# A change to a kernel

A Trainium2 kernel in raw Bass for eight cores. Each change is traced through the code before it is run; then its result is given, and at the end why.

## The inputs

From the reference program:

~~~python
D_MODEL = 1024
BATCH = 1
SEQ = 2048
DEPTH = 1
DN_HEADS = 4
DN_HEAD_DIM = 128
DN_WIDTH = DN_HEADS * DN_HEAD_DIM
CONV_WIDTH = 4
CHUNK = 64
DA_HEADS = 4
DA_QK_DIM = 64
DA_V_DIM = 2 * DA_QK_DIM
DA_WIDTH = DA_HEADS * DA_V_DIM
DA_QK_WIDTH = DA_HEADS * 2 * DA_QK_DIM
LAYER_INDEX = 0
LAMBDA_INIT = 0.8 - 0.6 * math.exp(-0.3 * LAYER_INDEX)
Q_BLOCK = 128
EPS = 1e-6
NEG_INF = -1e30
IN_SPLITS = (3 * DN_WIDTH, DN_WIDTH, DN_HEADS, DN_HEADS,
             DA_QK_WIDTH, DA_QK_WIDTH, DA_WIDTH, DA_WIDTH,
             D_MODEL, D_MODEL)
N_IN = sum(IN_SPLITS)
IN_SPLIT_IDX = [int(i) for i in np.cumsum(IN_SPLITS)[:-1]]
kernel_name = "hybrid_gdn_diffattn_gated_merge"
_drawn_inputs = setup_inputs
def setup_inputs(seed: int = 0) -> dict:
    key = jax.random.key(seed)
    ks = jax.random.split(key, 20)
    nrm = lambda k, shape, s: jax.random.normal(k, shape, jnp.float32) * s
    dt = jnp.exp(jax.random.uniform(ks[5], (DN_HEADS,), jnp.float32,
                                    math.log(1e-3), math.log(1e-1)))
    return {
        "x": nrm(ks[0], (BATCH, SEQ, D_MODEL), 1.0),
        "norm_w": 1.0 + nrm(ks[1], (D_MODEL,), 0.02),
        "w_in": nrm(ks[2], (D_MODEL, N_IN), D_MODEL ** -0.5),
        "conv_w": nrm(ks[3], (CONV_WIDTH, 3 * DN_WIDTH), CONV_WIDTH ** -0.5),
        "a_log": jnp.log(jax.random.uniform(ks[4], (DN_HEADS,), jnp.float32, 1.0, 16.0)),
        "dt_bias": dt + jnp.log(-jnp.expm1(-dt)),
        "dn_norm_w": 1.0 + nrm(ks[6], (DN_HEAD_DIM,), 0.02),
        "q_norm_w": 1.0 + nrm(ks[7], (DA_QK_DIM,), 0.02),
        "k_norm_w": 1.0 + nrm(ks[8], (DA_QK_DIM,), 0.02),
        "lambda_q1": nrm(ks[9], (DA_QK_DIM,), 0.1),
        "lambda_k1": nrm(ks[10], (DA_QK_DIM,), 0.1),
        "lambda_q2": nrm(ks[11], (DA_QK_DIM,), 0.1),
        "lambda_k2": nrm(ks[12], (DA_QK_DIM,), 0.1),
        "da_norm_w": 1.0 + nrm(ks[13], (DA_V_DIM,), 0.02),
        "w_out_a": nrm(ks[14], (DN_WIDTH, D_MODEL), DN_WIDTH ** -0.5),
        "w_out_b": nrm(ks[15], (DA_WIDTH, D_MODEL), DA_WIDTH ** -0.5),
        "w_out": nrm(ks[16], (D_MODEL, D_MODEL), D_MODEL ** -0.5),
    }
def setup_inputs(seed=0):
    import zlib
    import numpy as np
    out = dict(_drawn_inputs(seed))
    spreads = {}
    factors = {'norm_w': 3.575,
     'dn_norm_w': 27.694,
     'q_norm_w': 8.0,
     'k_norm_w': 8.0,
     'lambda_q1': 28.768,
     'lambda_k1': 43.231,
     'lambda_k2': 34.456,
     'da_norm_w': 35.109,
     'lambda_q2': 8.0}
    for name, (base, spread) in spreads.items():
        noise = np.random.default_rng([zlib.crc32(name.encode()), seed]).standard_normal(out[name].shape)
        drawn = base * np.exp(spread * noise) if base else spread * noise
        out[name] = __import__('jax').numpy.asarray(drawn.astype(out[name].dtype))
    for name, factor in factors.items():
        out[name] = (out[name] * factor).astype(out[name].dtype)
    return out
~~~

## The kernel

This version passes the check below. Parts that the changes do not touch are left out, as marked.

~~~python
from contextlib import ExitStack
import numpy as np
import concourse.bass as bass
from concourse import mybir
F32 = mybir.dt.float32
F32R = mybir.dt.float32r
BF16 = mybir.dt.bfloat16
ALU = mybir.AluOpType
ACT = mybir.ActivationFunctionType
AX_X = mybir.AxisListType.X
P = 128
CORES = 8
D_MODEL = 1024
SEQ = 2048
OWN = SEQ // CORES
HEADS = 4
HEAD = 128
QK = 64
WIDTH = HEADS * HEAD
KT = D_MODEL // P
TT = SEQ // P
OT = OWN // P
NB = 512
TG = SEQ // NB
EPS = 1e-6
TAPS = 4
LAMBDA_INIT = 0.2
CHAN_RAW = 3
CHAN_FIRST = (WIDTH, 0)
COL_AB = 4 * WIDTH
COL_Q = COL_AB + 2 * HEADS
COL_K = COL_Q + WIDTH
COL_V = COL_K + WIDTH
# ... lines 34 to 37 left out
class Consts:
# ... lines 39 to 43 left out
def phase_constants(nc, k, ins):
    with ExitStack() as ctx:
        s_load = ctx.enter_context(nc.semaphore("const_loaded"))
        s_fill = ctx.enter_context(nc.semaphore("const_filled"))
        s_made = ctx.enter_context(nc.semaphore("const_made"))
# ... lines 49 to 69 left out
            nc.gpsimd.tensor_copy(k.ident_b[:, :], k.ident[:, :]).then_inc(s_made, 1)
            pool.wait_ge(s_made, 3)
        @block.vector
# ... lines 73 to 78 stand in the diff
    def __init__(self, nc, k, ins, ctx, ps):
        self.nc, self.k, self.ins, self.ps = nc, k, ins, ps
        sem = lambda n: ctx.enter_context(nc.semaphore("dc_" + n))
        sb = lambda n, s: ctx.enter_context(nc.sbuf_tensor("dc_" + n, s, F32))
        self.a_log, self.dt_b = sb("a_log", [P, HEADS]), sb("dt_bias", [P, HEADS])
        self.y, self.ab, self.e, self.eb, self.half = (sb(n, [P, HEADS, TT]) for n in ("y", "abs", "e", "eb", "half"))
        self.ones, self.gt = sb("ones", [P, P]), k.gt
        self.s_ld, self.s_v, self.s_a, self.s_mm, self.s_m = (sem(n) for n in ("loaded", "vector_done", "scalar_done", "summed", "masks"))
# ... lines 87 to 89 left out
    def pool_masks(self, pool):
        nc, gt = self.nc, self.gt
        for tile, value in ((self.ones[:, :], 1.0), (gt[:, :], 1.0), (self.half[:, :, :], 0.5)):
            nc.gpsimd.memset(tile, value).then_inc(self.s_m, 1)
        pool.wait_ge(self.s_m, 3)
        nc.gpsimd.affine_select(out=gt[:, :], in_=gt[:, :], compare_op=ALU.is_gt, fill=0.0, base=0,
# ... lines 96 to 99 left out
    def vector(self, dve):
# ... lines 101 to 106 left out
        nc.vector.tensor_scalar(ab[:, :, :], y[:, :, :], -1.0, None, ALU.mult).then_inc(s_v, 1)
# ... lines 108 to 115 left out
        nc.vector.scalar_tensor_tensor(k.g[:, :, :], y[:, :, :], -1.0, self.a_log[:, :, None].to_broadcast([P, HEADS, TT]),
                                       ALU.mult, ALU.mult).then_inc(s_v, 1)
# ... lines 118 to 151 left out
def phase_attn_proj(nc, k, ins, h_hi, h_lo, w_in, q_s, k_s, v_s):
    X_RING = 4
    CB = NB // P
    TB = KT // CB
    PIECE = 2
    PIECES = KT // PIECE
    RING = 4
# ... lines 159 to 162 left out
    V_, K_, Q_ = range(3)
    tiles = [(V_, t) for t in range(TT)] + [(K_, t) for t in range(TT)] + [(Q_, t) for t in range(TT - OT, TT)]
    order = {n: n - TT for n in range(TT, len(tiles))}
    NORMED = len(order)
    first_of = {cat: next(n for n, (c, _) in enumerate(tiles) if c == cat) for cat in (V_, K_, Q_)}
    with ExitStack() as ctx:
        sem = lambda n: ctx.enter_context(nc.semaphore("ap_" + n))
# ... lines 170 to 172 left out
        x_ring = sb("x_ring", [P, X_RING, D_MODEL])
# ... lines 174 to 180 left out
        ps = ctx.enter_context(nc.psum_tensor("ap_ps", [P, RING, NB], F32))
        psT = ctx.enter_context(nc.psum_tensor("ap_psT", [P, 2, NB], F32))
        ps_decay = ctx.enter_context(nc.psum_tensor("ap_ps_decay", [P, 3, TT * HEADS], F32))
        s_w = [sem(f"w{j}_loaded") for j in range(PIECES)]
        s_whi, s_wlo = sem("w_hi_ready"), sem("w_lo_ready")
        s_mm, s_used = sem("projected"), sem("weights_used")
# ... lines 187 to 194 stand in the diff
        k.spent = range(k.first_spent, decay.s_m.num + 1)
        block = ctx.enter_context(nc.Block())
        w_v = w_in.rearrange("(c p) n -> p c n", p=P)
        cols = {K_: COL_K, V_: COL_V, Q_: COL_Q}
# ... lines 199 to 207 left out
        def _(sp):
            def load_w(cat):
                for j in range(PIECES):
                    rows = slice(j * PIECE, (j + 1) * PIECE)
# ... lines 212 to 214 left out
                    if cat == V_:
                        with nc.allow_non_contiguous_dma(reason="8 logit columns, once"):
                            sp.dma_start(w_raw[:, j, :, 0:LOGITS], w_v[:, rows, COL_AB:COL_AB + LOGITS]).then_inc(s_w[j], 16)
                    sp.dma_start(w_raw[:, j, :, at:at + WIDTH], w_v[:, rows, cols[cat]:cols[cat] + WIDTH]).then_inc(s_w[j], 16)
            def load_x(t):
                if t >= X_RING:
                    sp.wait_ge(s_xtr, (t - X_RING + 1) * TB)
                sp.dma_start(x_ring[:, t % X_RING, :], ins["x"][t * P:(t + 1) * P, :]).then_inc(s_x[t % X_RING], 16)
# ... lines 223 to 228 left out
            for n, (cat, t) in enumerate(tiles):
                if cat == V_ and t + X_RING < TT:
                    load_x(t + X_RING)
                if n == TT - X_RING:
                    with nc.allow_non_contiguous_dma(reason="convolution taps, once"):
                        for j in range(TAPS):
                            sp.dma_start(k.taps[:, :, j], k.conv_w[j].rearrange("(c p) -> p c", p=P)).then_inc(s_taps, 16)
# ... lines 236 to 241 left out
                if cat == V_:
                    sp.wait_ge(s_va, n + 1)
                    sp.wait_ge(s_vb, n + 1)
                    sp.dma_start(v_s[t * P:(t + 1) * P, :], v_out[:, n % 2]).then_inc(s_vst[n % 2], 16)
                else:
                    m = order[n]
                    sp.wait_ge(s_lo, m + 1)
                    own = t if cat == K_ else t - (TT - OT)
# ... lines 250 to 259 stand in the diff
            for t in range(TT):
                pool.wait_ge(s_xms, t + 1)
                nc.gpsimd.tensor_tensor(rms[:, t:t + 1], ms[:, t:t + 1], k.minus_half[:, 0:1], ALU.pow).then_inc(s_xrs, 1)
            for n, m in order.items():
# ... lines 264 to 270 left out
        def _(act):
# ... lines 272 to 280 left out
            def hi(n):
                m = order[n]
                act.wait_ge(s_tr, m + 1)
                if m >= 2:
                    act.wait_ge(s_st[m % 2], m // 2 * 32)
# ... lines 286 to 288 left out
            def x_square(t):
                act.wait_ge(s_x[t % X_RING], (t // X_RING + 1) * 16)
                if t:
                    act.wait_ge(s_xsq, t)
                nc.scalar.activation(squares, x_ring[:, t % X_RING, :], ACT.Square, accum_out=ms[:, t:t + 1]).then_inc(s_xsq, 1)
# ... lines 294 to 304 left out
            for n, (cat, t) in enumerate(tiles):
# ... lines 306 to 314 left out
                if cat == V_:
                    if n >= 2:
                        act.wait_ge(s_vst[n % 2], n // 2 * 16)
# ... lines 318 to 333 left out
        def _(dve):
# ... lines 335 to 340 left out
            def lo(n):
# ... lines 342 to 344 left out
                nc.vector.scalar_tensor_tensor(out_lo[:, m % 2], psT[:, m % 2, :].rearrange("p (h t) -> p h t", h=HEADS), w[:, 0:1],
                                               out_hi[:, m % 2].bitcast(F32), ALU.mult, ALU.subtract).then_inc(s_lo, 1)
            def x_mean(t):
                dve.wait_ge(s_xsq, t + 1)
                nc.vector.tensor_scalar(ms[:, t:t + 1], ms[:, t:t + 1], 1.0 / D_MODEL, EPS, ALU.mult, ALU.add).then_inc(s_xms, 1)
            def x_scale(t):
                dve.wait_ge(s_xrs, t + 1)
                nc.vector.tensor_scalar(x_ring[:, t % X_RING, :], x_ring[:, t % X_RING, :], rms[:, t:t + 1], None, ALU.mult).then_inc(s_xn, 1)
# ... lines 353 to 366 left out
            for n, (cat, t) in enumerate(tiles):
# ... lines 368 to 377 left out
                if cat == V_:
                    dve.wait_ge(s_mm, n + 1)
                    if n >= 2:
                        dve.wait_ge(s_vst[n % 2], n // 2 * 16)
                    nc.vector.tensor_copy(v_out[:, n % 2, VH - LOGITS:WIDTH], ps[:, n % 2 * 2 + 1, 0:VH]).then_inc(s_vb, 1)
                else:
# ... lines 384 to 389 left out
                    nc.vector.tensor_scalar(ss[:, m % 2], ss[:, m % 2], 1.0 / QK, EPS, ALU.mult, ALU.add).then_inc(s_ms, 1)
# ... lines 391 to 393 left out
                    nc.vector.tensor_tensor(heads(kn[:, m % 2]), heads(ps[:, n % RING, :]),
                                            rs[:, m % 2, :, None].to_broadcast([P, 2 * HEADS, QK]), ALU.mult).then_inc(s_kn, 1)
# ... lines 396 to 402 left out
        def _(pe):
# ... lines 404 to 421 left out
            for n, (cat, t) in enumerate(tiles):
                rows = slice(t * P, (t + 1) * P)
# ... lines 424 to 454 left out
def phase_chan_proj(nc, k, h_hi, h_lo, w_in, a_s, qa_s, z_s, g_s):
# ... lines 456 to 458 left out
    RAW, RING, ROWS = CHAN_RAW, 2, 4
# ... lines 460 to 470 left out
    for j in range(KV * TG):
        kv = Turn()
        kv.own, kv.no, kv.tile, kv.group, kv.width, kv.lead = False, j, j // TG, j % TG, NB, 0
        kv.new_weights, kv.conv = kv.group == 0, True
        turns.append(kv)
        if j < OWN_TILES:
            own = Turn()
            own.own, own.no, own.tile, own.group, own.width = True, j, j, None, OWN
# ... lines 479 to 481 left out
    tiles, convs, normed, gate_rows, kv_units, own_units = [], [], [], [], [], []
    for u, turn in enumerate(turns):
        turn.at = u
        for there, group in ((turn.new_weights, tiles), (turn.conv, convs), (turn.conv and (turn.own or turn.tile < HEADS), normed),
                             (not turn.conv, gate_rows), (not turn.own, kv_units), (turn.own, own_units)):
            if there:
                group.append(turn)
    number = lambda group, turn: group.index(turn)
    tap_tile = lambda turn: turn.tile if turn.own else turn.tile + HEADS
    with ExitStack() as ctx:
        sem = lambda n: ctx.enter_context(nc.semaphore("cp_" + n))
# ... lines 493 to 498 left out
        row = sb("row", [P, ROWS, OWN])
# ... lines 500 to 503 left out
        ps = ctx.enter_context(nc.psum_tensor("cp_ps", [P, BANKS * NB], F32))
        ps_own = ctx.enter_context(nc.psum_tensor("cp_ps_own", [P, OWN_BANKS, NB], F32))
        psT = ctx.enter_context(nc.psum_tensor("cp_psT", [P, 2, NB], F32))
        s_w = k.s_chan
        s_whi, s_wlo, s_mm = sem("w_hi_ready"), sem("w_lo_ready"), sem("projected")
# ... lines 509 to 515 stand in the diff
        tile_no = {(t.own, t.tile): p for p, t in enumerate(tiles)}
        def bank(turn, back=0, start=0):
            at = turn.lead - back + start
            if turn.own:
# ... lines 520 to 524 left out
        def _(sp):
# ... lines 526 to 534 left out
            for u in range(len(turns) + LAG + 1):
# ... lines 536 to 541 left out
                if done.conv:
                    v = number(convs, done)
                    sp.wait_ge(s_out, v + 1)
                    dst = qa_s[done.tile] if done.own else a_s[done.tile, done.group * NB:(done.group + 1) * NB, :]
                    sp.dma_start(dst.rearrange("(b p) d -> p b d", p=P), out_t[:, v % 2, 0:done.width // P]).then_inc(s_st[v % 2], 16)
                else:
# ... lines 548 to 557 stand in the diff
                pool.wait_ge(s_ms, m + 1)
                if m >= 2:
                    pool.wait_ge(s_out, number(convs, normed[m - 2]) + 1)
                b = turn.width // P
# ... lines 562 to 564 left out
        def _(act):
            def split_w(turn):
                p = tile_no[turn.own, turn.tile]
                act.wait_ge(s_w[p % RAW], (p // RAW + 1) * 16)
                kind = own_units if turn.own else kv_units
# ... lines 570 to 573 left out
            def start_taps(turn):
                v = number(convs, turn)
# ... lines 576 to 578 left out
                nc.scalar.activation(acc[:, v % 2, 0:turn.width], bank(turn), ACT.Copy,
                                     scale=taps[:, tap_tile(turn), TAPS - 1:TAPS]).then_inc(s_tap3, 1)
            def activate(turn):
                v = number(convs, turn)
# ... lines 583 to 586 left out
            def square(turn):
                v, m = number(convs, turn), number(normed, turn)
# ... lines 589 to 592 left out
            def gate(turn):
                r = number(gate_rows, turn)
                act.wait_ge(s_mm, turn.at + 1)
                if r >= ROWS:
                    act.wait_ge(s_str[r % ROWS], r // ROWS * 16)
                if r < KV:
                    nc.scalar.activation(row[:, r % ROWS], bank(turn), ACT.Silu).then_inc(s_row, 1)
                else:
                    nc.scalar.activation(row[:, r % ROWS], bank(turn), ACT.Tanh, scale=0.5).then_inc(s_tanh, 1)
# ... lines 602 to 607 stand in the diff
                    split_w(tile)
                if turn and turn.conv:
                    start_taps(turn)
# ... lines 611 to 617 left out
        def _(dve):
# ... lines 619 to 623 left out
            def add_taps(turn):
                v = number(convs, turn)
                dve.wait_ge(s_tap3, v + 1)
                for i in range(HALO):
# ... lines 628 to 630 left out
                    start = back if turn.group == 0 else 0
                    part = acc[:, v % 2, start:turn.width]
                    nc.vector.scalar_tensor_tensor(part, bank(turn, back, start), taps[:, tap_tile(turn), TAPS - 1 - back:TAPS - back],
                                                   part, ALU.mult, ALU.add).then_inc(s_conv, 1)
            def norm_scale(turn):
                m, b = number(normed, turn), turn.width // P
# ... lines 637 to 642 left out
                nc.vector.tensor_scalar(ss[:, m % 2, 0:b], ss[:, m % 2, 0:b], EPS, float(HEAD) if turn.own else 1.0,
                                        ALU.add, ALU.mult).then_inc(s_ms, 1)
            def write_out(turn):
                v, b = number(convs, turn), turn.width // P
                src = psT[:, v % 2, 0:turn.width].rearrange("p (b d) -> p b d", d=HEAD)
                if v >= 2:
                    dve.wait_ge(s_st[v % 2], v // 2 * 16)
                if turn in normed:
# ... lines 651 to 653 left out
                    if not turn.own:
                        factor = key_rs[:, m % 2, 0:b]
                        nc.vector.tensor_tensor(factor, rs[:, m % 2, 0:b], k.sqrt_beta[:, turn.tile, turn.group * b:(turn.group + 1) * b],
                                                ALU.mult).then_inc(s_krs, 1)
# ... lines 658 to 661 left out
                nc.vector.tensor_tensor(out_t[:, v % 2, 0:b], src, factor[:, :, None].to_broadcast([P, b, HEAD]), ALU.mult).then_inc(s_out, 1)
            def gate(turn):
                r = number(gate_rows, turn)
                dve.wait_ge(s_tanh, r - KV + 1)
                nc.vector.tensor_scalar(row[:, r % ROWS], row[:, r % ROWS], 1.0, 0.5, ALU.add, ALU.mult).then_inc(s_row, 1)
# ... lines 667 to 682 left out
        def _(pe):
            def project(turn):
                if turn.new_weights:
                    pe.wait_ge(s_wlo, tile_no[turn.own, turn.tile] + 1)
                if turn.own and turn.no >= OWN_BANKS:
                    old = own_units[turn.no - OWN_BANKS]
                    if old.conv:
                        pe.wait_ge(s_conv, (number(convs, old) + 1) * HALO)
                    elif number(gate_rows, old) < KV:
                        pe.wait_ge(s_row, number(gate_rows, old) + 1)
                    else:
                        pe.wait_ge(s_tanh, number(gate_rows, old) - KV + 1)
                if not turn.own and turn.no >= BANKS:
                    old = kv_units[turn.no - BANKS + (turn.group != TG - 1)]
                    pe.wait_ge(s_conv, (number(convs, old) + 1) * HALO)
# ... lines 698 to 720 left out
class Steps:
    def __init__(self, names):
        self.names = names
        self.per_pass = len(names)
    def after(self, passes, name):
        return passes * self.per_pass + self.names.index(name) + 1
def phase_delta(nc, k, ins, a_s, qa_s, z_s, o_s, q_s, k_s, v_s):
    Q = NB // P
    PASSES, LAST = TG, TG - 1
    GROUPS = 2
    PER = PASSES // GROUPS
    OWN0 = Q - OT
    STREAMS = range(HEADS)
# ... lines 734 to 739 left out
    EARLY = PER * Q
    AT_ONCE = 9
    SHARE = -(-(STEPS - AT_ONCE) // EARLY)
    upto = lambda n, i=HEADS - 1: n * HEADS + i + 1
    group = lambda n: n // PER
    span = lambda n, i=None: slice(n % PER * PK, (n % PER + 1) * PK) if i is None else slice(n % PER * PK + i * Q, n % PER * PK + (i + 1) * Q)
    at = lambda t, i: t // Q % PER * PK + i * Q + t % Q
    own = lambda t: t >= TT - OT
    with ExitStack() as ctx:
        sem = lambda n: ctx.enter_context(nc.semaphore("dl_" + n))
        sb = lambda n, s, d=F32: ctx.enter_context(nc.sbuf_tensor("dl_" + n, s, d))
        gt, not_up_b = k.gt, k.not_up_b
        dnw = sb("dnw", [P, 1])
        neg_eg = sb("neg_eg", [P, HEADS, TT])
        K, KT_ = sb("K", [P, PASSES, HEADS, Q, P]), sb("KT", [P, PASSES, HEADS, Q, P])
        V = sb("V", [P, PER, HEADS, Q, P])
# ... lines 756 to 761 left out
        Lg = sb("Lg", [P, HEADS, Q, P])
        T6 = Lg[:, :, :, :].rearrange("p h q t -> p (h q t)").rearrange("p (n f) -> p n f", n=PER)
        bias_in = Lg[:, :, :, :].rearrange("p h q t -> p (h q t)")
        S, vn = sb("S", [P, HEADS, P]), sb("vn", [P, HEADS, P])
        DI = sb("DI", [P, HEADS, OT, P])
        ss, rr = sb("ss", [P, HEADS, OT]), sb("rr", [P, HEADS, OT])
# ... lines 768 to 772 left out
        on, oz = eighth(K, 1, 0), eighth(K, 1, 1)
        hi, lo = eighth(KT_, 1, 0), eighth(KT_, 1, 1)
        psA = [ctx.enter_context(nc.psum_tensor(f"dl_psA{i}", [P, NB], F32)) for i in STREAMS]
        psB = [ctx.enter_context(nc.psum_tensor(f"dl_psB{i}", [P, NB], F32)) for i in STREAMS]
        ps = lambda n: (psB, psA)[n % 2]
# ... lines 778 to 783 stand in the diff
        s_place = sem("blocks_placed")
        s_t5, s_t5c, s_y5, s_y5c = sem("level5_first"), sem("level5_first_copied"), sem("level5"), sem("level5_copied")
        s_t6, s_t6c, s_y6, s_y6c = sem("level6_first"), sem("level6_first_copied"), sem("level6"), sem("level6_copied")
        s_kd, s_qd = sem("keys_decayed"), sem("queries_decayed")
# ... lines 788 to 792 left out
        rows = lambda ap, n=Q: ap[:, None, :].to_broadcast([P, n, P])
        cols = lambda ap, n=Q: ap[:, :, None].to_broadcast([P, n, P])
# ... lines 795 to 804 left out
        def _(sp):
            def load_k(n):
                for i in STREAMS:
                    sp.dma_start(K[:, n, i], a_s[i, n * NB:(n + 1) * NB, :].rearrange("(q p) d -> p q d", p=P)).then_inc(s_k[n], 16)
            def load_v(n):
                if n >= PER:
# ... lines 811 to 824 stand in the diff
                sp.dma_start(flat(Z[:, i]), z_s[i]).then_inc(s_q, 16)
            load_v(2)
            sp.wait_ge(s_pv, EARLY * HEADS)
# ... lines 828 to 832 left out
            early.load_values(sp, v_s, 0, early.values[:, :, :])
            for i in STREAMS:
                sp.wait_ge(s_lo, i + 1)
                for part, tile in enumerate((hi, lo)):
                    sp.dma_start(o_s[i, part], flat(tile[:, i])).then_inc(s_st, 16)
            sp.wait_ge(s_st, 2 * HEADS * 16)
        @block.gpsimd
# ... lines 840 to 857 stand in the diff
            for i in STREAMS:
                pool.wait_ge(s_d, upto(LAST, i))
                nc.gpsimd.tensor_tensor(DI[:, i], LT[LAST // PER][:, span(LAST, i), :][:, OWN0:Q, :], rows(k.ident[:, :], OT), ALU.add).then_inc(s_di, 1)
            decay_own_keys()
            pool.wait_ge(s_q, 2 * HEADS * 16)
            for i in STREAMS:
                nc.gpsimd.tensor_tensor(Qd[:, i], Qt[:, i], cols(k.eg[:, i, TT - OT:TT], OT), ALU.mult).then_inc(s_qd, 1)
            for i in STREAMS:
                pool.wait_ge(s_ms, i + 1)
                nc.gpsimd.tensor_tensor(rr[:, i], ss[:, i], k.minus_half[:, 0:OT], ALU.pow).then_inc(s_rr, 1)
            for i in STREAMS:
# ... lines 869 to 871 left out
        def _(act):
            def copy(dst, src, scale=1.0):
                return nc.scalar.activation(dst, src, ACT.Copy, scale=scale)
            def prepare(n):
                for i in STREAMS:
                    act.wait_ge(s_dt, upto(n, i))
                    nc.scalar.activation(flat(LT[group(n)][:, span(n, i), :]), ps(n)[i][:, :], ACT.Exp).then_inc(s_d, 1)
                for i in STREAMS:
                    act.wait_ge(s_tk, upto(n, i))
                    copy(KT_[:, n, i].rearrange("p q t -> p (q t)"), ps(n)[i][:, :]).then_inc(s_kt, 1)
            def gather(n):
                act.wait_ge(s_lt, upto(n))
                if n >= PER:
                    act.wait_ge(s_in, group(n))
                for b in range(P // BLK):
                    copy(rows_in[quad(b), span(n), :], LT[group(n)][quad(b), span(n), quad(b)]).then_inc(s_rows, 1)
# ... lines 888 to 892 left out
            def level5(n):
                (_, b), j = level_banks(n)
                g = group(n)
# ... lines 896 to 905 left out
            def level6(n):
                (_, b), j = level_banks(n)
                g, k0 = group(n), n % PER * PK
# ... lines 909 to 916 left out
            def state(t):
                for i in STREAMS:
                    act.wait_ge(s_pv, t * HEADS + i + 1)
                    copy(vn[:, i], bankV(i), 1.0 if own(t) else k.erest[:, i, t:t + 1]).then_inc(s_vn, 1)
                if own(t):
                    for i in STREAMS:
                        act.wait_ge(s_o, (t - TT + OT) * HEADS + i + 1)
                        copy(oS[:, i, t - TT + OT], bankO(i)).then_inc(s_oc, 1)
                if t == LAST * Q:
                    for i in STREAMS:
# ... lines 927 to 942 left out
            for i in STREAMS:
                act.wait_ge(s_oc, OT * HEADS)
                nc.scalar.activation(sq[:, i], oS[:, i], ACT.Square).then_inc(s_sq, 1)
            for i in STREAMS:
                act.wait_ge(s_oz, i + 1)
# ... lines 948 to 953 stand in the diff
            def products(n):
                for i in STREAMS:
                    dve.wait_ge(s_g, upto(n, i))
                    if n == LAST:
                        dve.wait_ge(s_di, i + 1)
                    lt = flat(LT[group(n)][:, span(n, i), :])
                    nc.vector.tensor_tensor(lt, ps(n)[i][:, :], lt, ALU.mult).then_inc(s_lt, 1)
            def blocks_in(g):
# ... lines 962 to 964 left out
                nc.vector.tensor_scalar(T[:, :, :], A[:, :, :], -1.0, None, ALU.mult).then_inc(s_sub, 1)
# ... lines 966 to 968 left out
            def substitute(g, j):
# ... lines 970 to 973 left out
                nc.vector.tensor_tensor(part, A[:, j + 1:BLK, j:j + 1].to_broadcast(shape), T[:, j:j + 1, 0:j].to_broadcast(shape), ALU.mult).then_inc(s_fwd, 1)
# ... lines 975 to 990 left out
            def residual(t):
                n, q = t // Q, t % Q
                dve.wait_ge(s_v[n], HEADS * 16)
                for i in STREAMS:
                    dve.wait_ge(s_ks, t * HEADS + i + 1)
                    v = V[:, n % PER, i, q, :]
                    nc.vector.scalar_tensor_tensor(v, bankKS(i), neg_eg[:, i, t:t + 1], v, ALU.mult, ALU.add).then_inc(s_r, 1)
            def state(t):
                for i in STREAMS:
                    dve.wait_ge(s_ps, t * HEADS + i + 1)
                    nc.vector.scalar_tensor_tensor(S[:, i], S[:, i], k.elast[:, i, t:t + 1], bankS(i), ALU.mult, ALU.add).then_inc(s_S, 1)
# ... lines 1002 to 1025 left out
            for t in range(EARLY, TT):
                residual(t)
                state(t)
                if t == LAST * Q + 1:
                    for i in STREAMS:
                        dve.wait_ge(s_aqk, i + 1)
                        nc.vector.tensor_tensor(flat(AT[:, i]), psB[i][:, 0:OWN], flat(DI[:, i]), ALU.mult).then_inc(s_at, 1)
            for i in STREAMS:
# ... lines 1034 to 1036 left out
                nc.vector.tensor_scalar(ss[:, i], ss[:, i], 1.0 / HEAD, EPS, ALU.mult, ALU.add).then_inc(s_ms, 1)
            for i in STREAMS:
                dve.wait_ge(s_rr, i + 1)
                nc.vector.tensor_tensor(on[:, i], oS[:, i], cols(rr[:, i], OT), ALU.mult).then_inc(s_on, 1)
            for i in STREAMS:
                dve.wait_ge(s_to, i + 1)
                dve.wait_ge(s_q, 2 * HEADS * 16)
                nc.vector.scalar_tensor_tensor(flat(oz[:, i]), psA[i][:, 0:OWN], dnw[:, 0:1], flat(Z[:, i]), ALU.mult, ALU.mult).then_inc(s_oz, 1)
            dve.wait_ge(early.s_b, 16)
            nc.vector.tensor_copy(early.bias[:, :], bias_in).then_inc(early.s_bias, 1)
        @block.tensor
# ... lines 1048 to 1054 stand in the diff
                    for q in range(Q):
                        last = nc.tensor.matmul(ps(n)[i][:, q * P:(q + 1) * P], Lg[:, i, q, :], k.tri_incl[:, :], start=False, stop=q == Q - 1)
                    last.then_inc(s_dt, 1)
                for i in STREAMS:
                    pe.wait_ge(s_k[n], HEADS * 16)
                    pe.wait_ge(s_d, upto(n, i))
                    for q in range(Q):
                        last = nc.tensor.transpose(ps(n)[i][:, q * P:(q + 1) * P], K[:, n, i, q, :], k.ident[:, :])
                    last.then_inc(s_tk, 1)
                for i in STREAMS:
                    pe.wait_ge(s_kt, upto(n, i))
                    for q in range(Q):
# ... lines 1067 to 1069 left out
            def level5_first(n):
                (a, _), j = level_banks(n)
                g, k0 = group(n), n % PER * PK
# ... lines 1073 to 1079 left out
            def level5(n):
                (_, b), j = level_banks(n)
                g, k0 = group(n), n % PER * PK
# ... lines 1083 to 1174 left out
class Early:
# ... lines 1176 to 1183 left out
        self.values = sb("values", [P, TT, HEAD], F32)
        self.q, self.q_low = sb("q", [P, HEADS, 2, OWN]), sb("q_low", [P, HEADS, 2, OWN])
        self.bias = sb("bias", [P, SEQ], BF16)
    def semaphores(self, nc, ctx):
        sem = lambda n: ctx.enter_context(nc.semaphore("early_" + n))
        self.s_k = [[sem(f"k{h}_half{x}_loaded") for x in range(2)] for h in range(HEADS)]
# ... lines 1190 to 1205 left out
class Ahead:
    RAW, GATES = 8, 4
    ROWS = [(name, j) for name, n in (("w_out_a", WIDTH // P), ("w_out_b", WIDTH // P), ("w_out", D_MODEL // P)) for j in range(n)]
    def __init__(self, nc, ctx):
        sb = lambda n, s, d=F32: ctx.enter_context(nc.sbuf_tensor("ahead_" + n, s, d))
        sem = lambda n: ctx.enter_context(nc.semaphore("ahead_" + n))
        self.rows = sb("rows", [P, self.RAW, D_MODEL])
        self.o = sb("o", [P, 2 * HEADS, 2, OWN], F32R)
        self.gates = sb("gates", [P, self.GATES, 2, OWN])
        self.s_rows = [sem(f"row{i}_loaded") for i in range(self.RAW)]
        self.s_gates = [sem(f"gates{i}_loaded") for i in range(self.GATES)]
        self.s_o = sem("branch_loaded")
    def load_row(self, sp, ins, j):
        name, row = self.ROWS[j]
        sp.dma_start(self.rows[:, j % self.RAW, :], ins[name][row * P:(row + 1) * P, :]).then_inc(self.s_rows[j % self.RAW], 16)
# ... lines 1221 to 1225 left out
def phase_attention(nc, k, ins, q_s, k_s, v_s, z_s, o_s, g_s):
# ... lines 1227 to 1229 left out
    EBUF = LAG + 1
# ... lines 1231 to 1275 left out
    with ExitStack() as ctx:
        sem = lambda n: ctx.enter_context(nc.semaphore("at_" + n))
# ... lines 1278 to 1339 left out
        def _(pool):
# ... lines 1341 to 1348 left out
            def scale(y):
                b, c = CHUNKS[y]
                s, cols = b % EBUF, slice(c * NB, c * NB + width(b, c))
                if c == 0:
                    pool.wait_ge(s_fc, FC.after(b, "F"))
                nc.gpsimd.tensor_tensor(E[:, s, 0, cols], E[:, s, 0, cols], F[:, s, 0, c:c + 1].to_broadcast([P, width(b, c)]),
                                        ALU.mult).then_inc(s_sc, 1)
# ... lines 1356 to 1413 left out
        def _(dve):
# ... lines 1415 to 1435 left out
            def factor_step(name, b):
# ... lines 1437 to 1444 left out
                if name == "fl":
                    dve.wait_ge(s_f, p + 1)
                    dve.wait_ge(s_ex, 2 * (S_RING + cu(b + 1, 0)))
                    nc.vector.tensor_tensor(fl[:, s, :, 0:n], f[:, s, :, 0:n], l[:, s, :, 0:n], ALU.mult).then_inc(s_fc, 1)
# ... lines 1449 to 1454 left out
                if name == "rc":
                    dve.wait_ge(s_fc, FC.after(p, "rL"))
                    nc.vector.tensor_tensor(rc[:, s, :], rL[:, s, :], coef[:, :], ALU.mult).then_inc(s_fc, 1)
                if name == "F":
                    dve.wait_ge(s_fc, FC.after(p, "rc"))
                    nc.vector.tensor_tensor(F[:, s, :, 0:n], f[:, s, :, 0:n], wide(rc), ALU.mult).then_inc(s_fc, 1)
            def combine(y):
                b, c = CHUNKS[y]
                s, cols = b % EBUF, slice(c * NB, c * NB + width(b, c))
                dve.wait_ge(s_sc, y + 1)
                nc.vector.scalar_tensor_tensor(E[:, s, 0, cols], E[:, s, 1, cols], F[:, s, 1, c:c + 1], E[:, s, 0, cols],
                                               ALU.mult, ALU.add).then_inc(s_cb, 1)
# ... lines 1467 to 1475 left out
            def mean(g):
# ... lines 1477 to 1484 left out
                nc.vector.tensor_scalar(ss[:, :], ss[:, :], 1.0 / (HEAD * SHRINK * SHRINK), EPS, ALU.mult, ALU.add).then_inc(s_ms, 1)
            def normalise(g):
                n = g
                dve.wait_ge(s_r, 1 + n + 1)
                nc.vector.tensor_tensor(fits[:, :], fits[:, :], r[:, :], ALU.mult).then_inc(s_rf, 1)
                dve.wait_ge(s_rf, n + 1)
                nc.vector.tensor_tensor(oacc[:, g % G_RING], oacc[:, g % G_RING], fits[:, :, None].to_broadcast([P, GB, HEAD]), ALU.mult).then_inc(s_on, 1)
            def gate(g):
# ... lines 1493 to 1496 left out
                nc.vector.scalar_tensor_tensor(oz[:, :, :], psT[:, :, :], danw[:, 0:1], Z[:, g % 2], ALU.mult, ALU.mult).then_inc(s_oz, 1)
# ... lines 1498 to 1516 left out
        def _(pe):
# ... lines 1518 to 1547 left out
            def values(y):
# ... lines 1549 to 1575 left out
def phase_output(nc, k, ins, g_s, out):
# ... lines 1577 to 1580 left out
    HALVES = D_MODEL // NB
    UNITS = TILES * HALVES
    RING, RAW = Ahead.GATES, Ahead.RAW
    ROWS = Ahead.ROWS
    PIECES = len(ROWS)
    on_pool = lambda j: j < RAW and j % 3 == 2
    with ExitStack() as ctx:
        sem = lambda n: ctx.enter_context(nc.semaphore("out_" + n))
# ... lines 1589 to 1596 left out
        s_x = sem("x_loaded")
        s_whi, s_lo_v, s_lo_p = sem("w_hi_ready"), sem("w_lo_ready_vector"), sem("w_lo_ready_pool")
        s_y, s_t, s_sum, s_yhi, s_ylo = sem("branches_projected"), sem("gated"), sem("merged"), sem("y_hi_ready"), sem("y_lo_ready")
        s_mm, s_add, s_st = sem("out_projected"), sem("residual_added"), sem("stored")
        block = ctx.enter_context(nc.Block())
        x = ins["x"]
        def wait_split(engine, j):
            engine.wait_ge(s_lo_p if on_pool(j) else s_lo_v, sum(on_pool(i) == on_pool(j) for i in range(j + 1)))
# ... lines 1605 to 1608 left out
        def _(sp):
# ... lines 1610 to 1616 left out
            for i in range(TILES):
                wait_split(sp, RAW + i)
                tok = SEQ - OWN + i * P
                sp.dma_start(xt(i), x[tok:tok + P, :]).then_inc(s_x, 16)
            for i in range(TILES):
                sp.wait_ge(s_add, (i + 1) * HALVES)
                sp.dma_start(out[i * P:(i + 1) * P, :], xt(i)).then_inc(s_st, 16)
            sp.wait_ge(s_st, TILES * 16)
# ... lines 1625 to 1650 left out
        def _(dve):
            def gated(n):
                dve.wait_ge(s_y, n + 1)
                dve.wait_ge(k.ahead.s_gates[n % RING], (n // RING + 1) * 16)
                nc.vector.tensor_tensor(gates[:, n % RING], psY[:, n % RING], gates[:, n % RING], ALU.mult).then_inc(s_t, 1)
# ... lines 1656 to 1669 left out
            dve.wait_ge(s_x, TILES * 16)
            for u in range(UNITS):
                i, cols = u // HALVES, slice(u % HALVES * NB, (u % HALVES + 1) * NB)
                dve.wait_ge(s_mm, u + 1)
                nc.vector.tensor_tensor(xt(i)[:, cols], psX[:, u, :], xt(i)[:, cols], ALU.add).then_inc(s_add, 1)
        @block.tensor
        def _(pe):
            def branch(n, b):
# ... lines 1678 to 1681 left out
                cols = slice(n * P, (n + 1) * P)
# ... lines 1683 to 1690 left out
            def project(u):
                tok, cols = slice(u // HALVES * P, (u // HALVES + 1) * P), slice(u % HALVES * NB, (u % HALVES + 1) * NB)
                for c in range(NT):
# ... lines 1694 to 1696 left out
                    last = split3(nc, psX[:, u, :], y_hi[:, c, tok], y_lo[:, c, tok],
                                  w_hi[:, 2 * KA + c, cols], w_lo[:, 2 * KA + c, cols], c == 0, c == NT - 1)
# ... lines 1699 to 1707 left out
def build(nc, ins, out):
# ... lines 1709 to 1717 left out
    with ExitStack() as ctx:
# ... lines 1719 to 1726 left out
        k.g, k.beta, k.sqrt_beta = (sb("tok_" + n, [P, HEADS, TT]) for n in ("g", "beta", "sqrt_beta"))
        k.eg, k.erest, k.elast = (sb("tok_" + n, [P, HEADS, TT]) for n in ("eg", "erest", "elast"))
        k.qw_col, k.kw_col = sb("qw_col", [P, 1]), sb("kw_col", [P, 1])
# ... lines 1730 to 1735 stand in the diff
        k.gt, k.not_up_b = sb("gt", [P, P]), sb("not_up_b", [P, NB // P, P], BF16)
        with ExitStack() as pc:
            sb = lambda n, s, d=F32: pc.enter_context(nc.sbuf_tensor(n, s, d))
# ... lines 1739 to 1754 left out
def kernel(**inputs):
# ... lines 1756 to 1763 left out
    for core in range(CORES):
# ... lines 1765 to 1770 left out
    ins = {name: nc.dram_tensor("in_" + name, a.shape, _mybir.dt.from_np(a.dtype), kind="ExternalInput").ap()
# ... lines 1772 to 1776 left out
~~~

## The check

Each version is built for the chip and then run in the instruction-level simulator with its race detector on. The run must end, and the outputs must be finite and agree with the reference within bounds. A version can fail by a data race, a semaphore race, a deadlock, NaN or inf, wrong values, a read of memory that it has not written, or a refusal by the build. The simulator fills memory that was never written with NaN and refuses most reads of bytes that still belong to an earlier tile.

## Change 1, to the kernel above

~~~diff
--- before.py
+++ after.py
@@ -73,6 +73,15 @@
         def _(dve):
             dve.wait_ge(s_load, 16 * 5)
             nc.vector.tensor_scalar(k.qw_col[:, :], k.qw_col[:, :], float(QK) ** -0.5, None, ALU.mult)
+class Stored:
+    def __init__(self, nc, ctx):
+        sem = lambda n: ctx.enter_context(nc.semaphore("stored_" + n))
+        self.norm, self.v, self.convs = ([sem(f"{n}{i}") for i in range(2)] for n in ("keys_queries", "values", "convs"))
+        self.rows = [sem(f"rows{i}") for i in range(4)]
+        self.norm_end, self.v_end = [(TT + OT) // 2 * 32] * 2, [TT // 2 * 16] * 2
+    def wait(self, sp, group, end):
+        for semaphore, count in zip(group, end):
+            sp.wait_ge(semaphore, count)
 class Decay:
     V = ("bias", "neg", "abs", "max0", "one_plus", "g_pos", "g", "b_plus", "beta")
     A = ("exp_a", "exp_abs", "exp_b", "ln", "eg", "erest", "elast")
@@ -187,8 +196,8 @@
         s_sq, s_ss, s_ms, s_rs = sem("squared"), sem("summed"), sem("mean_ready"), sem("rstd_ready")
         s_kn, s_va, s_vb = sem("normed"), sem("logits_and_values_copied"), sem("values_copied")
         s_tr, s_hi, s_lo = sem("transposed"), sem("hi_ready"), sem("lo_ready")
-        s_st, s_vst = [sem("stored0"), sem("stored1")], [sem("v_stored0"), sem("v_stored1")]
-        s_x, s_taps = [sem(f"x{i}_loaded") for i in range(X_RING)], sem("taps_loaded")
+        s_st, s_vst, s_taps = k.s_stored.norm, k.s_stored.v, k.s_taps
+        s_x = [sem(f"x{i}_loaded") for i in range(X_RING)]
         s_xsq, s_xms, s_xrs, s_xn = sem("x_squared"), sem("x_mean_ready"), sem("x_rstd_ready"), sem("x_scaled")
         s_xtr, s_xhi, s_xlo = sem("x_transposed"), sem("h_hi_ready"), sem("h_lo_ready")
         decay = Decay(nc, k, ins, ctx, ps_decay)
@@ -250,10 +259,6 @@
                     dst = (k_s if cat == K_ else q_s)[:, :, :, own * P:(own + 1) * P]
                     for part, tile in enumerate((out_hi, out_lo)):
                         sp.dma_start(dst[part].rearrange("h p t -> p h t"), tile[:, m % 2].bitcast(F32)).then_inc(s_st[m % 2], 16)
-            for i in range(2):
-                sp.wait_ge(s_st[i], NORMED // 2 * 32)
-                sp.wait_ge(s_vst[i], TT // 2 * 16)
-            sp.wait_ge(s_taps, TAPS * 16)
         @block.gpsimd
         def _(pool):
             decay.pool_masks(pool)
@@ -509,7 +514,7 @@
         s_tap3, s_conv, s_silu, s_tr = sem("last_tap"), sem("tap_added"), sem("activated"), sem("transposed")
         s_sq, s_ss, s_ms, s_rs = sem("squared"), sem("summed"), sem("mean_ready"), sem("rnorm_ready")
         s_krs, s_out = sem("key_factor"), sem("out_ready")
-        s_tanh, s_row, s_st, s_str = sem("tanh_ready"), sem("gate_ready"), [sem("stored0"), sem("stored1")], [sem(f"gate_stored{i}") for i in range(ROWS)]
+        s_tanh, s_row, s_st, s_str = sem("tanh_ready"), sem("gate_ready"), k.s_stored.convs, k.s_stored.rows
         block = ctx.enter_context(nc.Block())
         w_v = w_in.rearrange("(c p) n -> p c n", p=P)
         weights = lambda turn: [t[:, turn.tile % RING] for t in ((own_hi, own_lo) if turn.own else (kv_hi, kv_lo))]
@@ -548,10 +553,9 @@
                     r = number(gate_rows, done)
                     sp.wait_ge(s_row, r + 1)
                     sp.dma_start(z_s[r] if r < KV else g_s[r - KV], row[:, r % ROWS]).then_inc(s_str[r % ROWS], 16)
-            for i in range(2):
-                sp.wait_ge(s_st[i], len(convs) // 2 * 16)
-            for i in range(ROWS):
-                sp.wait_ge(s_str[i], len(gate_rows) // ROWS * 16)
+            k.s_stored.keys_end = [sum(v % 2 == i for v in range(number(convs, kv_units[HEADS * TG - 1]) + 1)) * 16 for i in range(2)]
+            k.s_stored.convs_end = [len(convs) // 2 * 16] * 2
+            k.s_stored.rows_end = [len(gate_rows) // ROWS * 16] * ROWS
         @block.gpsimd
         def _(pool):
             for m, turn in enumerate(normed):
@@ -602,6 +606,7 @@
             for u in range(AHEAD):
                 if turns[u].new_weights:
                     split_w(turns[u])
+            act.wait_ge(k.s_taps, TAPS * 16)
             for u in range(len(turns) + LAG):
                 turn, late = turns[u] if u < len(turns) else None, turns[u - LAG] if u >= LAG else None
                 for tile in splits_at(u):
@@ -778,6 +783,7 @@
         s_w, s_k, s_v = sem("weight_loaded"), [sem(f"k_loaded{n}") for n in range(PASSES)], [sem(f"v_loaded{n}") for n in range(PASSES)]
         s_q, s_st = sem("qz_loaded"), sem("stored")
         s_zero, s_state, s_neg = sem("zeros_written"), sem("state_zeroed"), sem("neg_decay")
+        s_lg0 = sem("log_decay_first_pass")
         s_lg, s_dt, s_d = sem("log_decay"), sem("decay_summed"), sem("decay")
         s_tk, s_kt, s_g, s_di, s_lt = sem("keys_transposed"), sem("keys_copied"), sem("products"), sem("decay_kept"), sem("products_decayed")
         s_rows, s_in, s_sub, s_fwd, s_out = sem("rows_gathered"), sem("blocks_in"), sem("blocks_started"), sem("substituted"), sem("blocks_out")
@@ -811,14 +817,20 @@
                     sp.wait_ge(s_pv, ((n - PER + 1) * Q) * HEADS)
                 for i in STREAMS:
                     sp.dma_start(V[:, n % PER, i], a_s[HEADS + i, n * NB:(n + 1) * NB, :].rearrange("(q p) d -> p q d", p=P)).then_inc(s_v[n], 16)
+            stored = k.s_stored
+            stored.wait(sp, stored.convs, stored.keys_end)
             load_k(0)
             load_k(1)
             with nc.allow_non_contiguous_dma(reason="one weight per partition, once"):
                 sp.dma_start(dnw[:, :], ins["dn_norm_w"].rearrange("(p o) -> p o", o=1)).then_inc(s_w, 16)
             load_k(2)
             load_k(3)
+            stored.wait(sp, stored.convs, stored.convs_end)
             load_v(0)
             load_v(1)
+            stored.wait(sp, stored.rows, stored.rows_end)
+            stored.wait(sp, stored.norm, stored.norm_end)
+            stored.wait(sp, stored.v, stored.v_end)
             sp.wait_ge(s_y6, PER)
             for i in STREAMS:
                 sp.dma_start(Qt[:, i], qa_s[i].rearrange("(q p) d -> p q d", p=P)).then_inc(s_q, 16)
@@ -840,18 +852,16 @@
         def _(pool):
             def log_decay(n):
                 for i in STREAMS:
-                    if n:
-                        pool.wait_ge(s_dt, upto(n - 1, i))
+                    pool.wait_ge(s_dt, upto(n - 1, i))
                     nc.gpsimd.tensor_tensor(Lg[:, i], rows(gt[:, :]), cols(k.g[:, i, n * Q:(n + 1) * Q]), ALU.mult).then_inc(s_lg, 1)
             def decay_own_keys():
                 for i in STREAMS:
                     pool.wait_ge(s_tk, upto(LAST, i))
                     keys = K[:, LAST, i, OWN0:Q]
                     nc.gpsimd.tensor_tensor(keys, keys, cols(k.erest[:, i, TT - OT:TT], OT), ALU.mult).then_inc(s_kd, 1)
-            log_decay(0)
             nc.gpsimd.memset(Y[0][:, :, :], 0.0).then_inc(s_zero, 1)
+            log_decay(1)
             nc.gpsimd.memset(X[:, :, :], 0.0).then_inc(s_zero, 1)
-            log_decay(1)
             nc.gpsimd.memset(Y[1][:, :, :], 0.0).then_inc(s_zero, 1)
             log_decay(2)
             log_decay(3)
@@ -948,6 +958,8 @@
                 copy(hi[:, i].bitcast(F32R), oz[:, i]).then_inc(s_hi, 1)
         @block.vector
         def _(dve):
+            for i in STREAMS:
+                nc.vector.tensor_tensor(Lg[:, i], rows(gt[:, :]), cols(k.g[:, i, 0:Q]), ALU.mult).then_inc(s_lg0, 1)
             nc.vector.memset(S[:, :, :], 0.0).then_inc(s_state, 1)
             nc.vector.tensor_scalar(neg_eg[:, :, :], k.eg[:, :, :], -1.0, None, ALU.mult).then_inc(s_neg, 1)
             dve.wait_ge(s_w, 16)
@@ -1048,7 +1060,10 @@
         def _(pe):
             def prepare(n):
                 for i in STREAMS:
-                    pe.wait_ge(s_lg, upto(n, i))
+                    if n:
+                        pe.wait_ge(s_lg, upto(n - 1, i))
+                    else:
+                        pe.wait_ge(s_lg0, i + 1)
                     if n >= 2:
                         pe.wait_ge(s_lt, upto(n - 2, i))
                     nc.tensor.matmul(ps(n)[i][:, :], k.ident_b[:, :], flat(not_up_b[:, :, :]), start=True, stop=False)
@@ -1730,6 +1745,8 @@
         k.taps = sb("taps", [P, 3 * HEADS, TAPS])
         k.early_loads = Early()
         k.early_loads.semaphores(nc, ctx)
+        k.s_stored = Stored(nc, ctx)
+        k.s_taps = ctx.enter_context(nc.semaphore("taps_loaded"))
         k.s_chan = [ctx.enter_context(nc.semaphore(f"chan_w{i}_loaded")) for i in range(CHAN_RAW)]
         masks = ctx.enter_context(ExitStack())
         sb = lambda n, s, d=F32: masks.enter_context(nc.sbuf_tensor(n, s, d))
~~~

### Trace

1. The diff, in order.
- `Stored`: 2+2+2+4 = 10 semaphores, counts and a `wait` helper.
- Attention projection: `s_st`, `s_vst`, `s_taps` become kernel-wide.
- Its closing SP waits are removed (buffers `out_hi`, `out_lo`, `v_out`, `k.taps`).
- Channel projection: `s_st`, `s_str` become kernel-wide.
- Its closing waits turn into recorded counts (buffers `out_t`, `row`).
- ACT gains a wait on `k.s_taps`.
- Delta: new `s_lg0`.
- Delta SP: staged waits before loads of `K`, `V`, `Qt`, `Z`.
- Delta Pool: no pass 0, memsets reordered.
- Delta DVE: writes `Lg` for pass 0.
- Delta PE: waits renumbered.
- Build: `k.s_stored`, `k.s_taps`.

2. Attention counts. `NORMED` = 16 + 2 = 18. Each `m` adds 32 to `s_st[m % 2]`, giving 9 * 32 = 288. `norm_end` = 18 // 2 * 32 = 288. The values give 8 * 16 = 128, and `v_end` = 128. Can an intermediate value be met by mixed DMAs? `act.wait_ge(s_st[m % 2], m // 2 * 32)` precedes reuse, so the two stores of one `m` are the only ones in flight on a semaphore, and every wait counts both. These counts close.

3. Taps. Four loads give 64, and `TAPS * 16` = 64. ACT waits before its loop, thus before `start_taps`. DVE reads `taps` in `add_taps` after `dve.wait_ge(s_tap3, v + 1)`, whose increment follows the ACT wait. If the local `taps` is `k.taps`, both readers are covered; that binding is left out. The allocation `k.taps = sb(...)` is kernel-wide, so the late DMA does not land in freed bytes.

4. Channel counts. For `keys_end`, unit `kv_units[15]` is the last of tiles 0 to 3 (4 groups each). The sum counts stores 0 to v by parity. `write_out` waits `v // 2 * 16` before overwriting a slot, so store v+2 is issued only after store v has landed. An intermediate count therefore identifies the stores that landed. `load_k` reads `a_s[i]`, i = 0..3, all covered. `load_v` reads `a_s[HEADS + i]` after `convs_end`. `Qt` needs `qa_s` (also convs) and `Z` needs `z_s` (rows): both waits precede. `early.load_values(sp, v_s, ...)` follows `v_end`. The DRAM read-after-write dependences in the printed lines are restored.

5. Are the recorded counts defined before use? The channel SP body sets them and delta's SP body reads them; the phases are traced in sequence. No missing attribute is seen.

6. `Lg`, pass 0. DVE writes `Lg[:, i]` and increments `s_lg0` to 1..4. PE waits `i + 1` for n = 0. Pool's first call is now `log_decay(1)`, which waits `s_dt` at `upto(0, i)` = i+1. PE raised that after reading `Lg[:, i]`, so the chain DVE, PE, Pool orders write, read and overwrite. For n = 1, PE waits `s_lg` at `upto(0, i)`, Pool's first four increments. For n = 3 it waits `upto(2, i)` = 9+i, and Pool makes 12 in all. This closes.

7. Could Pool now block PE? Pool does `Y[0]`, then waits for `s_dt` of pass 0 before zeroing `X`. In the printed lines PE's `s_dt` for pass 0 needs only `s_lg0`, the masks and `ident_b`, so it does not need `X`. The order of `s_zero` increments is still Y[0], X, Y[1]. No cycle appears.

8. Operand legality on DVE: fp32 SBUF inputs `gt` and `k.g` both start at partition 0, output SBUF. No quadrant mismatch arises.

9. `k.spent = range(k.first_spent, decay.s_m.num + 1)`. Can the range now cover live semaphores? `k.s_stored` is allocated between the early-load semaphores and `k.s_chan`, both also needed beyond that phase. A range starting above `k.s_chan` excludes it. The setting of `first_spent` is left out. The total grows by 10 + 1 kernel-wide and one in delta, against phase-local ones removed; the total cannot be formed.

10. Removed waits and the source bytes, attention into channel. `out_hi`, `out_lo`, `v_out` are SBUF sources of the last stores. The last values are n = 14, 15 and the last normed pairs m = 16, 17. In-loop waits on these groups ask only for the slot's previous use, so the final counts are not waited for until delta. The phase's tensors are released at its `with ExitStack()` exit. The Trainium skill's page on DMA says the ordering an author has is the completion semaphore. Does any channel buffer lie over these bytes? The allocations are left out, so overlap with early `kv_hi` or `acc` writes is not settled. What is printed is that no channel engine waits on the `norm` or `v` groups.

11. Channel into delta. The last two conv stores from `out_t` may still be reading SBUF when delta starts. The staged waits sit on SP only. Without any such wait run: DVE's new `Lg` writes, `nc.vector.memset(S[:, :, :], 0.0)`, the write of `neg_eg`, and Pool's `memset(Y[0])`. `load_k(0)` to `load_k(3)` run after `keys_end` only. ACT's `LT` and `KT_` follow without `rows_end`.

12. How much of SBUF does delta cover? Per partition: `K` is 4*4*4*128*4 = 32 KiB, `KT` 32, `V` 2*4*4*128*4 = 16, `Lg` 8, `S` and `vn` 2 each, `DI` 4: 96 KiB. `LT` per group, `X`, `Y[0]` and `Y[1]` come on top, along with `early.values` (16*128*4 = 8 KiB) if it is live here. The phase takes much of the 208 KiB, so the released `out_t` (at least 2*512*4 = 4 KiB) and `row` (4*256*4 = 4 KiB) quite likely fall under some delta buffer. They are safe if that buffer is loaded or written after the matching SP wait, as `V` is. Early writers `Lg`, `S`, `Y[0]`, `K`, `KT_`, `LT` are a large share. Exact addresses are not derivable from the printed lines.

13. Weighing. Counts, DRAM dependences, the `Lg` handover and progress all hold. The new waits are placed by what delta's DMAs read from DRAM; nothing printed protects the SBUF sources of the late stores from unwaited writes by DVE, Pool or ACT. That missing edge is certain in the code, while the overlap itself is only likely. A layout keeping those tiles clear of early writers would let it pass. The forecast is an unordered SBUF read by a store against a next-phase write, at either phase boundary.

Verdict before the run: it fails with a data race (chance of passing: 42 in 100).

### Result

The version failed with a data race.

~~~text
RaceCondition: Single-core race (core 0)
WRITE(dl_Y0) without proper synchronization with prior op READ(cp_out_t) that updates stored_convs0 to 288, but this WRITE only waited on stored_convs0 >= 272. The prior op is SDMA packets on HWDGE queue of SP (qSPDynamicHW) engines 0,1,2,3,4,5,6,7,8,9,10,11,12,13,14,15 (#189 on engine 0).
Prior Instruction I-3031 :  SP DMACopy wait:S[cp_out_ready]>=35 out=[dt.float32@a_s_set+1966080:[[128, 128], [16384, 4], [1, 128]]] in=[dt.float32@cp_out_t_set:[[1024, 128], [128, 4], [1, 128]]] queue=qSPDynamicHW mode=Copy oob_is_err=True cce_op=AluOpType.bypass single_packet=False ant_dge_precooked=True  update:S[stored_convs0]+=16
Current Instruction I-5961 :  PL Memset out=[dt.float32@dl_Y0_set:[[4096, 128], [1, 4096]]] mode=Const constant=0  update:S[dl_zeros_written]++1
~~~

## Trying a fix

Step 11 found this: Pool's `memset(Y[0])`, I-5961, writes `dl_Y0` over `cp_out_t`, still read by I-3031. It holds 272, not 288, of `stored_convs0`. DVE's first writes share the slip, so both engines need every stored group; ACT's `LT` follows through `s_lg0`.

~~~diff
--- before.py
+++ after.py
@@ -83,4 +83,9 @@
         for semaphore, count in zip(group, end):
             sp.wait_ge(semaphore, count)
+    def wait_all(self, engine):
+        self.wait(engine, self.convs, self.convs_end)
+        self.wait(engine, self.rows, self.rows_end)
+        self.wait(engine, self.norm, self.norm_end)
+        self.wait(engine, self.v, self.v_end)
 class Decay:
     V = ("bias", "neg", "abs", "max0", "one_plus", "g_pos", "g", "b_plus", "beta")
@@ -860,4 +865,5 @@
                     keys = K[:, LAST, i, OWN0:Q]
                     nc.gpsimd.tensor_tensor(keys, keys, cols(k.erest[:, i, TT - OT:TT], OT), ALU.mult).then_inc(s_kd, 1)
+            k.s_stored.wait_all(pool)
             nc.gpsimd.memset(Y[0][:, :, :], 0.0).then_inc(s_zero, 1)
             log_decay(1)
@@ -959,4 +965,5 @@
         @block.vector
         def _(dve):
+            k.s_stored.wait_all(dve)
             for i in STREAMS:
                 nc.vector.tensor_tensor(Lg[:, i], rows(gt[:, :]), cols(k.g[:, i, 0:Q]), ALU.mult).then_inc(s_lg0, 1)
~~~

Pool and DVE now hold the final count of each group before their first write, so `Y[0]`, `Lg` and `S` follow the stores' reads. All stores were issued in earlier phases, so no wait can form a cycle. The `K` loads stay behind `keys_end` only, and `K` likely lies where the released `h_hi` and `h_lo` were. A race there, or an early ACT write in left-out lines, is the remaining risk; passing is likelier than not. Chance of passing: 80 in 100.

The patched version passed the check.

The run confirms that the reported race is gone; the patched version was not run on a chip. The patch cures the fault but over-orders. "both engines need every stored group" goes too far: the message shows `stored_convs0` for Pool. The rest guesses at left-out layout, as does the place of `K`, and no hunk ran alone. Given up is the overlap of the last stores with pass 0 of `Lg`. The `K` loads still follow `keys_end` alone, and `load_v(0)` and `load_v(1)` still come before the SP waits for `rows_end`, `norm_end` and `v_end`; whether those loads touch bytes of a late store depends on the layout, which is left out.

## Why change 1 failed

The deciding rule comes from the Trainium skill's DMA page: only the full completion count shows that the data has landed. Before the change, the channel SP body met that count with `sp.wait_ge(s_st[i], len(convs) // 2 * 16)` before its block ended. How the end of a block holds the other engines is not printed; that kernel passed, which agrees with delta's engines starting only after SP's wait. The change moved the wait into delta's SP body, and Pool's `memset(Y[0])` does not follow it. A chip would be exposed too, because the store could send zeros into `a_s`. How often it would happen is not run.

The trace in hindsight. The forecast was right. Step 11 decided it. Step 12 rested on a guess about addresses; the message settles the overlap for `Y[0]` with `out_t` and leaves `row`, `Lg`, `S` and `K` unsettled. Step 12 also counts `V` as loaded after both waits, but `load_v(0)` and `load_v(1)` follow `convs_end`, which covers `out_t`, and are issued before the wait for `rows_end`. Step 10's other boundary is not reported: the patched version adds no wait in the channel phase and passed, so the check found no race there in that layout. The channel phase still has no wait on the `norm` or `v` groups. Steps 3 and 9 left bindings open; the pass shows no fault from them but does not print the lines.

To carry over. When the closing waits of a phase move to a later one, check every engine and every DMA load that can write SBUF bytes the earlier phase released, not just the loads that read the stored DRAM data: each needs an order after the stores that read those bytes, and a wait for their full count before its first write to them, directly or through another engine, gives it.
